# A change to a kernel

A Trainium2 kernel in raw Bass. Each change is traced through the code before it is run; then its result is given, and at the end why.

## The inputs

From the reference program:

~~~python
D_MODEL = 1024
BATCH = 1
SEQ = 1024
DEPTH = 1
DEC_BATCH = 1
DEC_SEQ = 32
PAST_LEN = 256
CHUNK = 64
GLA_HEADS = 4
GLA_DK = 128
GLA_DV = 128
GLA_RANK = 16
GLA_TAU = 16.0
SWA_HEADS = 8
SWA_KV_HEADS = 2
SWA_GROUP = SWA_HEADS // SWA_KV_HEADS
SWA_HD = 64
WINDOW = 128
SWA_BAND = WINDOW // CHUNK
ROPE_DIM = SWA_HD // 4
ROPE_THETA = 500000.0
MEM_TOKENS = 256
MEM_HEADS = 4
MEM_HD = 128
D_FF = 2816
CONV_W = 3
N_BRANCH = 3
ALPHA = (2 * DEPTH) ** 0.25
BETA = (8 * DEPTH) ** -0.25
LN_EPS = 1e-5
IN_SIZES = (GLA_HEADS * GLA_DK, GLA_HEADS * GLA_DK, GLA_HEADS * GLA_DV, GLA_HEADS * GLA_DV, GLA_RANK,
            SWA_HEADS * SWA_HD, SWA_KV_HEADS * SWA_HD, SWA_KV_HEADS * SWA_HD,
            MEM_HEADS * MEM_HD, N_BRANCH * D_MODEL)
IN_COLS = sum(IN_SIZES)
SPLIT_AT = tuple(int(c) for c in np.cumsum(IN_SIZES)[:-1])
kernel_name = "hybrid_gla_swa_mem_convffn_step"
_drawn_inputs = setup_inputs
def setup_inputs(seed: int = 0) -> dict:
    key = jax.random.key(seed)
    ks = iter(jax.random.split(key, 32))
    def nrm(shape, scale):
        return jax.random.normal(next(ks), shape, jnp.float32) * scale
    L, D, F = DEPTH, D_MODEL, D_FF
    return {
        "x_prompt": nrm((BATCH, SEQ, D), 1.0),
        "x_sample": nrm((DEC_BATCH, DEC_SEQ, D), 1.0),
        "cache_swa_k": nrm((L, DEC_BATCH, WINDOW, SWA_KV_HEADS, SWA_HD), 1.0),
        "cache_swa_v": nrm((L, DEC_BATCH, WINDOW, SWA_KV_HEADS, SWA_HD), 1.0),
        "state_gla": nrm((L, DEC_BATCH, GLA_HEADS, GLA_DK, GLA_DV), 1.0),
        "cache_mem_k": nrm((L, DEC_BATCH, MEM_TOKENS, MEM_HEADS, MEM_HD), 1.0),
        "cache_mem_v": nrm((L, DEC_BATCH, MEM_TOKENS, MEM_HEADS, MEM_HD), 1.0),
        "cache_ffn_conv": nrm((L, DEC_BATCH, CONV_W - 1, 2 * F), 1.0),
        "mem_prompt": nrm((BATCH, MEM_TOKENS, D), 1.0),
        "ln1_g": 1.0 + nrm((L, D), 0.02),
        "ln1_b": nrm((L, D), 0.02),
        "ln2_g": 1.0 + nrm((L, D), 0.02),
        "ln2_b": nrm((L, D), 0.02),
        "w_in": nrm((L, D, IN_COLS), D ** -0.5),
        "b_gate": nrm((L, N_BRANCH * D), 0.02),
        "w_gla_a2": nrm((L, GLA_RANK, GLA_HEADS * GLA_DK), GLA_RANK ** -0.5),
        "b_gla_a": nrm((L, GLA_HEADS * GLA_DK), 0.1),
        "gla_norm_g": 1.0 + nrm((L, GLA_DV), 0.02),
        "swa_sinks": nrm((L, SWA_HEADS), 0.5),
        "w_mem_kv": nrm((L, D, 2 * MEM_HEADS * MEM_HD), D ** -0.5),
        "w_br_gla": nrm((L, GLA_HEADS * GLA_DV, D), (GLA_HEADS * GLA_DV) ** -0.5),
        "w_br_swa": nrm((L, SWA_HEADS * SWA_HD, D), (SWA_HEADS * SWA_HD) ** -0.5),
        "w_br_mem": nrm((L, MEM_HEADS * MEM_HD, D), (MEM_HEADS * MEM_HD) ** -0.5),
        "w_o": nrm((L, D, D), D ** -0.5 * BETA),
        "w_up": nrm((L, D, 2 * F), D ** -0.5),
        "conv_w": nrm((L, CONV_W, 2 * F), CONV_W ** -0.5),
        "conv_b": nrm((L, 2 * F), 0.02),
        "w_down": nrm((L, F, D), F ** -0.5 * BETA),
    }
def setup_inputs(seed=0):
    import zlib
    import numpy as np
    out = dict(_drawn_inputs(seed))
    spreads = {}
    factors = {'ln1_g': 2.713,
     'ln1_b': 2.78,
     'ln2_g': 22.515,
     'ln2_b': 23.098,
     'b_gate': 8.0,
     'gla_norm_g': 24.195,
     'swa_sinks': 200.0,
     'conv_b': 6.538,
     'cache_mem_k': 3.519,
     'w_br_swa': 8.0}
    for name, (base, spread) in spreads.items():
        noise = np.random.default_rng([zlib.crc32(name.encode()), seed]).standard_normal(out[name].shape)
        drawn = base * np.exp(spread * noise) if base else spread * noise
        out[name] = __import__('jax').numpy.asarray(drawn.astype(out[name].dtype))
    for name, factor in factors.items():
        out[name] = (out[name] * factor).astype(out[name].dtype)
    return out
~~~

## The kernel

This version passes the check below. Parts that the changes do not touch are left out, as marked.

~~~python
from contextlib import ExitStack
import numpy as np
import concourse.bass as bass
from concourse import mybir
F32 = mybir.dt.float32
F32R = mybir.dt.float32r
I32 = mybir.dt.int32
ALU = mybir.AluOpType
ACT = mybir.ActivationFunctionType
AX_X = mybir.AxisListType.X
P = 128
D = 1024
KD = D // P
SEQ, DEC = 1024, 32
GAP = 2
SAMPLE = SEQ + GAP
TT = SAMPLE + DEC
GROUPS = ((0, 352), (352, 352), (704, TT - 704))
GW = GROUPS[2][1]
NT = SEQ // P
# ... lines 21 to 28 left out
H = 4
BLK = 64
RANK = 16
DFF = 2816
NF = DFF // P
MEM = 256
PAST = 256
ROPE_DIM, ROPE_THETA, SWA_HD = 16, 500000.0, 64
# ... lines 37 to 46 left out
T_ATT = 32
# ... lines 48 to 50 left out
T_WO = 70
T_FFN = 78
PW0, PW1, PBG, PW2, PCB, PGN, PHI = 0, NF * 2, NF * 4, NF * 4 + 24, NF * 6 + 24, NF * 8 + 24, NF * 8 + 25
NPRM = PHI + NF * 4
def shape_constants():
# ... lines 56 to 63 left out
    half = ROPE_DIM // 2
# ... lines 65 to 82 left out
class Arena:
    def __init__(self, nc, base, size):
        self.nc, self.at, self.end = nc, base, base + size
    def take(self, name, shape, dtype):
        size = int(np.prod(shape[1:])) * 4
        t = self.nc.alloc_sbuf_tensor_at(name, shape, dtype, offset=self.at)
        self.at += align(size)
        assert self.at <= self.end, (name, self.at - self.end)
        return t
class Semaphores:
    def __init__(self, sem):
        self.w_split_hi, self.w_split_lo = map(sem, ("w_split_hi", "w_split_lo"))
# ... lines 95 to 101 stand in the diff
        self.ga_staged, self.v_staged, self.la_mm = map(sem, ("ga_staged", "v_staged", "la_mm"))
        self.abs_done, self.expabs_done, self.ln1p_done = map(sem, ("abs_done", "expabs_done", "ln1p_done"))
        self.la_ready, self.b_mm, self.b_copied = map(sem, ("la_ready", "b_mm", "b_copied"))
        self.epos_ready, self.eneg_ready, self.decay_ready = map(sem, ("epos_ready", "eneg_ready", "decay_ready"))
        self.diff_ready, self.etail_ready, self.qdec_ready = map(sem, ("diff_ready", "etail_ready", "qdec_ready"))
# ... lines 107 to 125 left out
        self.oh_split, self.ol_split, self.y_mm, self.part_done = map(sem, ("oh_split", "ol_split", "y_mm", "part_done"))
        self.acc_add, self.acc_ready, self.mix_hi_done = map(sem, ("acc_add", "acc_ready", "mix_hi_done"))
# ... lines 128 to 145 left out
def program(nc, I, O, ctx):
    sem = lambda name: ctx.enter_context(nc.semaphore(name))
    X_BYTES, Z_BYTES, B_BYTES, RING_BYTES = 2 * KD * TT * 4, 16 * TT * 4, 12 * TT * 4, 6 * 4096
    X_AT = align(nc.sbuf_base)
    Z_AT = X_AT + X_BYTES
    B_AT = Z_AT + Z_BYTES
    R_AT = B_AT + B_BYTES
    S_AT = R_AT + RING_BYTES
    at = nc.alloc_sbuf_tensor_at
    act_hi = at("act_hi", [P, KD, TT], F32R, offset=X_AT)
    act_lo = at("act_lo", [P, KD, TT], F32R, offset=X_AT + KD * TT * 4)
# ... lines 157 to 162 left out
    w_raw = [ring.take(f"w_raw{i}", [P, KD, P], F32) for i in range(2)]
# ... lines 164 to 171 left out
    X0 = 9 * D * 4
    x_rows = at("x_rows", [P, 9, D], F32, offset=B_AT)
    up0 = Arena(nc, B_AT + X0, B_BYTES - X0)
    wa2 = up0.take("wa2", [33, 512], F32)
# ... lines 176 to 183 stand in the diff
    S_b = up0.take("S_b", [P, H, P], F32)
    prow = [at(f"prow{i}", [P, P], F32, offset=Z_AT + 512 * i) for i in range(3)]
    g = Arena(nc, B_AT, X0)
# ... lines 187 to 241 left out
    ks_s = a.take("ks_s", [P, P + DEC], F32)
    mk_s = at("mk_s", [P, 2, 512], F32, offset=Z_AT + 8 * TT * 4)
# ... lines 244 to 246 left out
    k_out_s = xs.take("k_out_s", [DEC, P], F32)
    v_out_s = xs.take("v_out_s", [DEC, P], F32)
    spare = Arena(nc, Z_AT + 8 * TT * 4, 4 * TT * 4)
# ... lines 250 to 256 stand in the diff
    ln_mv = [n.take(f"ln_mv{i}", [P, 2], F32) for i in range(2)]
    ln_sd = [n.take(f"ln_sd{i}", [P, 1], F32) for i in range(2)]
    ln_rs = [n.take(f"ln_rs{i}", [P, 1], F32) for i in range(2)]
    ROWS_AT = n.at
    rows = [n.take(f"rows{i}", [P, D], F32) for i in range(2)]
    ln_g = n.take("ln_g", [P, D], F32)
    LNB_AT = n.at
    ln_b = n.take("ln_b", [P, D], F32)
    x_free = at("x_free", [P, 2 * KD, TT], F32, offset=X_AT)
# ... lines 266 to 301 left out
    psum = ctx.enter_context(nc.psum_tensor("banks", [P, 8, 512], F32))
    bank = lambda b: psum[:, b, :]
# ... lines 304 to 311 left out
    w_o = I["w_o"].rearrange("l (k p) c -> p (l k) c", p=P)
# ... lines 313 to 318 left out
    PS_GA, PS_GATE_A, PS_ATT, PS_MEM, PS_GATE_B, PS_END = 48, 51, 99, 129, 133, 157
    q = Semaphores(sem)
    w_landed = [sem(f"w_landed{i}") for i in range(2)]
    x_landed = [sem(f"x_landed{i}") for i in range(6)]
# ... lines 323 to 327 left out
    X_GROUP = (0, 1, 2, 3, 3, 4, 4, 5, 5)
    def tile_of(turn, slot):
        return turn * 2 + slot
    def tok(t):
        return (SAMPLE, DEC) if isinstance(t, int) and t == NT else (t * P, P)
# ... lines 333 to 335 left out
    LN2_POOL = (0, 1, 2, 3, 4, 6)
    LN2_BANKS = (4, 6, 4, 4, 6, 4, 0, 2, 4)
    LAST = NF - 1
    ND = 6 * 11
    X_ORDER = tuple((0, j) for j in (0, 1, 2, 6, 3, 4, 5)) + tuple((1, j) for j in range(NA))
    X0, H0 = 9, 9 + len(X_ORDER)
    A0, D0 = T_FFN, T_FFN
    KEPT = 16 * 9
    def wo_at(t):
        return TT - P if t == NT else t * P
    def mix_bank(p):
        return 4 - 2 * (p % 2)
# ... lines 348 to 352 left out
    def a_count(c, j):
        return FIRST_ORDER.index(j) + 1 if isinstance(c, int) and c == 0 else c * NA + (ORDER.index(j) + 1)
    def raw_count(c, par):
        if par:
            return 64 if isinstance(c, int) and c < 2 else c * 32 + 32
        return 32 * (A0 // 2 + 1) if isinstance(c, int) and c < 2 else c * 16 + 32 * (A0 // 2 + 1)
    def wait_raw(engine, c, par):
        if par:
            engine.wait_ge(raw_b_landed, raw_count(c, par))
        else:
            for half in range(2):
                engine.wait_ge(w_landed[half], raw_count(c, par))
# ... lines 365 to 381 left out
    def _(sp):
        def load(turn, slot, halves):
            if not (isinstance(turn, int) and turn == 0):
                sp.wait_ge(q.w_split_lo, tile_of(turn, slot) - 1)
            for dst, src in halves:
                sp.dma_start(dst, src).then_inc(w_landed[slot], 16)
# ... lines 388 to 392 left out
        def flat(slot, i, n):
            return w_raw[slot][:, 4 * i:4 * i + 4, :].rearrange("p k c -> p (k c)")
        sp.dma_start(ident[:, :], I["c_ident"]).then_inc(q.consts, 16)
        for t in range(9):
            if t < NT:
                sp.dma_start(x_rows[:, t, :], I["x_prompt"][0, t * P:(t + 1) * P, :]).then_inc(x_landed[X_GROUP[t]], 16)
            else:
                sp.dma_start(x_rows[0:DEC, t, :], I["x_sample"][0]).then_inc(x_landed[X_GROUP[t]], 16)
# ... lines 401 to 411 left out
            if t == 5:
                cols(0, 1, w_in, C_GQ + P)
# ... lines 414 to 421 stand in the diff
                cols(i, j, w_in, i * 256 + C_GQ + j * P)
        def gate_loop(turn0, chunk0, n, staging, stored0):
            for j in range(2):
                cols(turn0, j, w_in, C_GL + (chunk0 + j) * P)
            def stores(i):
                for j in range(2):
                    for s, (c, w) in enumerate(GROUPS):
                        sp.wait_ge(q.proj_free, stored0 + i * 6 + 3 * j + s + 1)
                        sp.dma_start(gates[bass.ds(i * 2 + chunk0 + j, 1), :, c:c + w].rearrange("a p c -> p (a c)"),
# ... lines 431 to 436 left out
        last = gate_loop(T_GATE_A // 2, 0, 8, gate_st, PS_GATE_A)
# ... lines 438 to 459 left out
        for h in range(2):
            with sp.Fori(0, 2) as i:
                for j in range(2):
                    load(i + (T_MEM // 2 + 2 * h), j, [(flat(j, s, 512), w_kv[:, bass.ds(i * 4 + 2 * j + s, 1), 512 * h:512 * h + 512]
                                                        .rearrange("p k c -> p (k c)")) for s in range(2)])
        last = gate_loop(T_GATE_B // 2, 16, 4, gate_st2, PS_GATE_B)
        def merge_tile(turn, slot, br, mp):
            dst = w_raw[slot][:, :, :].rearrange("p k c -> p (k c)").rearrange("p (k c) -> p k c", k=4)
            c = bass.ds(mp * 256, 256)
            if br == 0:
                load(turn, slot, [(dst[64 * s:64 * s + 64], w_br_swa[s, :, :, c]) for s in range(2)])
            else:
# ... lines 472 to 478 stand in the diff
        for s in range(3):
            sp.wait_ge(gate_stored[s], 16 * 24)
# ... lines 481 to 486 stand in the diff
                sp.dma_start(gate_in[j][:, :], gates[GATE_OF[k % 3] * KD + k // 3 * 2 + j]).then_inc(gate_landed[j], 16)
# ... lines 488 to 497 stand in the diff
                sp.dma_start(rows[p % 2][:, :], I["x_prompt"][0, t * P:(t + 1) * P, :]).then_inc(x_landed[p % 2], 16)
            else:
                sp.dma_start(rows[p % 2][P - DEC:P, :], I["x_sample"][0]).then_inc(x_landed[p % 2], 16)
        for p in range(2):
# ... lines 502 to 509 stand in the diff
                    sp.dma_start(raw4(par, half, i),
                                 w_up[:, 4 * i:4 * i + 4, bass.ds(c * P + half * DFF, P)]).then_inc(raw_b_landed if par else w_landed[half], 16)
        sp.wait_ge(q.w_split_lo, T_FFN)
# ... lines 513 to 530 left out
        def store_h(c):
            sp.wait_ge(q.hmul_done, c + 1)
            sp.dma_start(h_keep[:, bass.ds(c, 1), :].rearrange("p f c -> p (f c)"), conv[1][:, :]).then_inc(q.kept, 16)
# ... lines 534 to 542 left out
        def down(q_):
            g, mh, k2 = passes(q_)
            dst = w_raw[q_ % 2][:, :, :].rearrange("p (s k) c -> p s (k c)", s=2)
            if q_ >= 2:
                sp.wait_ge(q.w_split_lo, D0 + q_ - 1)
            for s in range(2):
                sp.dma_start(dst[:, s, :], w_down[:, 2 * k2 + s, 512 * mh:512 * mh + 512]).then_inc(w_landed[q_ % 2], 16)
# ... lines 550 to 570 left out
        for q_ in range(4, ND):
# ... lines 572 to 574 left out
            if q_ == 5:
                sp.wait_ge(q.kept, KEPT + 16 * NF)
                sp.wait_ge(q.u_edged, 6 * NF)
# ... lines 578 to 586 left out
            if q_ == 9:
                sp.wait_ge(q.prod_mm[1], NF * NA)
                sp.wait_ge(q.combined[1], 3 * NF)
                sp.dma_start(ln_g[:, :], I["ln2_g"].to_broadcast([P, D])).then_inc(q.ln_consts, 16)
                sp.dma_start(ln_b[:, :], I["ln2_b"].to_broadcast([P, D])).then_inc(q.ln_consts, 16)
# ... lines 592 to 594 left out
        for t in range(6, 9):
# ... lines 596 to 601 left out
            else:
                sp.dma_start(O["y_sample"][0], y_rows[t][0:DEC, :]).then_inc(y_stored, 16)
        sp.wait_ge(y_stored, 16 * 4)
# ... lines 605 to 611 stand in the diff
            pool.tensor_copy(ga_s[:, 0:w], ga_T[:, bass.ds(c, w)]).then_inc(q.ga_staged, 1)
            pool.wait_ge(q.v_turned, t)
            pool.tensor_copy(v_s[:, :, 0:w], z[:, 8:12, bass.ds(c, w)]).then_inc(q.v_staged, 1)
            pool.wait_ge(q.erec_ready, t + 1)
            pool.wait_ge(q.gla_out, t)
            pool.tensor_tensor(silu[:, :, 0:w], z[:, 12:16, bass.ds(c, w)], er[:, :, 0:w], ALU.mult).then_inc(q.silu_ready, 1)
        pool.wait_ge(q.proj_free, PS_GATE_A)
        gla_stage(0)
        with pool.Fori(1, NT) as t:
            gla_stage(t)
        pool.wait_ge(q.state_end, NT)
        pool.dma_start(O["p_gla"][0, 0].rearrange("h k v -> k h v"), S_a[:, :, :]).then_inc(q.st_state, 16)
        pool.dma_start(S_b[:, :, :], I["state_gla"][0, 0].rearrange("h k v -> k h v")).then_inc(q.state_in, 16)
        gla_stage(NT)
        pool.wait_ge(q.state_mid, NT + 1)
        pool.dma_start(O["s_gla"][0, 0].rearrange("h k v -> k h v"), S_a[:, :, :]).then_inc(q.st_state, 16)
# ... lines 628 to 633 left out
        def att_stage(t, b):
# ... lines 635 to 644 left out
            pool.tensor_copy(vs[b][:, 0:w], z[:, 9, bass.ds(c, w)]).then_inc(q.staged, 1)
        pool.wait_ge(q.rope_done, 15)
        pool.wait_ge(q.proj_free, PS_MEM)
# ... lines 648 to 650 left out
        pool.wait_ge(q.proj_free, PS_MEM + 2)
        pool.dma_start(O["p_mem_k"][0, 0].rearrange("(t p) h d -> p t (h d)", p=P), mk_rows[:, :, :]).then_inc(q.st_memk, 16)
        pool.wait_ge(q.proj_free, PS_MEM + 4)
        pool.dma_start(O["p_mem_v"][0, 0].rearrange("(t p) h d -> p t (h d)", p=P), mv[0][:, :, :]).then_inc(q.st_memv, 16)
        pool.dma_start(O["s_swa_k"][0, 0, 0:P - DEC], I["cache_swa_k"][0, 0, DEC:P]).then_inc(q.stored, 16)
        pool.dma_start(O["s_swa_v"][0, 0, 0:P - DEC], I["cache_swa_v"][0, 0, DEC:P]).then_inc(q.stored, 16)
# ... lines 657 to 675 left out
        def a_sums12(c, par, sums=a_sum):
# ... lines 677 to 685 left out
        def a_sums43(c, par, sums=a_sum):
# ... lines 687 to 734 left out
    def _(pe):
# ... lines 736 to 739 left out
        def dense(out, hi, lo, c, w, ready=None):
            for k in range(KD):
                if ready is not None:
                    pe.wait_ge(ready, k + 1)
                last = product(out, hi[:, k, :], lo[:, k, :], act_hi[:, k, c:c + w], act_lo[:, k, c:c + w],
                               k == 0, k == KD - 1)
            return last
        def tile_start(turn, slot):
            pe.wait_ge(q.w_split_lo, tile_of(turn, slot) + 1)
        def proj_slice(s, par, slot, gi):
            c, w = GROUPS[gi]
            if not (isinstance(s, int) and s < 2):
                pe.wait_ge(q.proj_free, s - 1)
            dense(bank(par)[:, 0:w], w_hi[slot], w_lo[slot], c, w).then_inc(q.proj_done, 1)
# ... lines 754 to 758 left out
        for t in range(9):
            w = tok(t)[1]
            pe.wait_ge(x_landed[X_GROUP[t]], 16 * X_GROUP.count(X_GROUP[t]))
# ... lines 762 to 773 left out
        for r, (n, c) in enumerate(((112, 0), (89, 112), (88, 201))):
            last = pe.transpose(bank(6)[:, c:c + n], prow[r][0:n, :], ident[0:n, 0:n])
        last.then_inc(q.prm_turned, 1)
        pe.wait_ge(q.x_lo_done, 9)
        proj_slice(2, 0, 0, 2)
        proj_tile(0, 1, 3, 1)
        with pe.Fori(1, 8) as i:
            proj_tile(i, 0, i * 6, 0)
            proj_tile(i, 1, i * 6 + 3, 1)
# ... lines 783 to 789 stand in the diff
            pe.matmul(bank(2)[0:w, :], ga_s[:, 0:w], wa2[:, :], start=True, stop=True).then_inc(q.la_mm, 1)
            fill(0)
# ... lines 792 to 803 left out
            pe.wait_ge(q.qdec_ready, t + 1)
# ... lines 805 to 824 left out
            for h in range(H):
                pe.matmul(bank4(6)[:, h, 0:w], v_tok[0:w, h, :], att[0:w, h, 0:w], start=(h == 0), stop=False,
                          skip_group_check=True)
# ... lines 828 to 833 left out
            if len(blocks) == 2:
                c, n = blocks[1]
                pe.wait_ge(q.state_mid, t + 1)
                for h in range(H):
                    last = pe.matmul(bank4(6)[:, h, c:c + n], s_out[:, h, :], q_dec[:, h, c:c + n], start=False,
                                     stop=True, skip_group_check=True)
                last.then_inc(q.o_mm, 1)
                for h in range(H):
                    last = pe.matmul(bank4(7)[:, h, :], kt_tok[c:c + n, h, :], v_tok[c:c + n, h, :], start=True, stop=True)
                last.then_inc(q.dsb_mm, 1)
# ... lines 844 to 861 stand in the diff
        pe.wait_ge(q.proj_free, PS_MEM)
        for k in range(15):
            c, (g0, w) = ROPE_CHUNKS[k // 3], GROUPS[k % 3]
            if k >= 2:
                pe.wait_ge(q.rope_sin, k - 1)
            pe.matmul(bank(2 + k % 2)[:, 0:w], turn[:, :], z[:, c, g0:g0 + w], start=True, stop=True).then_inc(q.rope_mm, 1)
# ... lines 868 to 874 left out
        for h in range(2):
            for k2 in range(4):
# ... lines 877 to 879 left out
                for t in range(2):
                    if k2 == 0:
                        pe.wait_ge(q.proj_free, PS_MEM + 2 * h + t - 1)
# ... lines 883 to 886 left out
                    if k2 == 3:
                        last.then_inc(q.proj_done, 1)
                    elif k2 < 3 and t == 1:
                        last.then_inc(q.mem_used, 1)
            if h == 0:
                pe.wait_ge(q.proj_free, PS_MEM + 2)
# ... lines 893 to 1042 left out
        def block_product(c, par, s, j, first=False):
# ... lines 1044 to 1094 left out
        for q_ in range(ND):
# ... lines 1096 to 1099 left out
            pe.wait_ge(q.w_split_lo, D0 + q_ + 1)
            if h_of(q_):
                pe.wait_ge(q.x_lo_done, H0 + h_of(q_)[0] + 1)
            if k2 == 0:
                if q_ == 0:
                    pe.wait_ge(q.snapped[0], 4 * NF)
                    pe.wait_ge(q.combined[0], 3 * NF)
                if q_ == 11:
                    pe.wait_ge(q.snapped[1], 4 * NF)
                    pe.wait_ge(q.combined[1], 3 * NF)
# ... lines 1110 to 1132 left out
    def _(act):
        def split_hi(turn, slot, dst=None, used=None):
            if used is not None:
                act.wait_ge(*used)
            act.wait_ge(w_landed[slot], (turn + 1) * 32)
            dst = w_hi[slot] if dst is None else dst
            act.activation(dst[:, :, :], w_raw[slot][:, :, :], ACT.Copy).then_inc(q.w_split_hi, 1)
        for t in range(9):
            c, w = tok(t)
            act.wait_ge(q.rows_turned, t + 1)
            act.activation(act_hi[:, :, c:c + w], pair8(2 + 2 * (t % 2))[:, :, 0:w], ACT.Copy).then_inc(q.x_hi_done, 1)
            if t in (1, 6):
# ... lines 1145 to 1166 stand in the diff
            if not (isinstance(stored, int) and stored == 0):
                act.wait_ge(gate_stored[gi], stored * 16)
            act.activation(staging[gi][:, 0:w], bank(par)[:, 0:w], ACT.Copy).then_inc(q.proj_free, 1)
        def gla_tile(t, fill):
            c, w = tok(t)
            blocks = w // min(w, BLK)
            bl = w // blocks
            act.wait_ge(q.la_mm, t + 1)
            act.activation(sp_a[0:w, :], bank(2)[0:w, :], ACT.Abs).then_inc(q.abs_done, 1)
            act.wait_ge(q.abs_done, t + 1)
            act.activation(sp_a[0:w, :], sp_a[0:w, :], ACT.Exp, scale=-1.0).then_inc(q.expabs_done, 1)
            act.wait_ge(q.expabs_done, t + 1)
            act.activation(sp_l[0:w, :], sp_a[0:w, :], ACT.Ln, bias=1.0).then_inc(q.ln1p_done, 1)
            fill(0)
            act.wait_ge(q.b_mm, t + 1)
            act.wait_ge(q.silu_ready, t)
            act.activation(b_s[:, :, 0:w], bank4(3)[:, :, 0:w], ACT.Copy).then_inc(q.b_copied, 1)
            act.wait_ge(q.o_normed, t)
            act.activation(e_p[:, :, 0:w], bank4(3)[:, :, 0:w], ACT.Exp).then_inc(q.epos_ready, 1)
            act.activation(e_n[:, :, 0:w], bank4(3)[:, :, 0:w], ACT.Exp, scale=-1.0).then_inc(q.eneg_ready, 1)
            act.wait_ge(q.state_end, t)
            act.activation(decay[:, :, 0:blocks], bank4(3)[:, :, bl - 1:w:bl], ACT.Exp).then_inc(q.decay_ready, 1)
            fill(1)
            act.wait_ge(q.diff_ready, t + 1)
            act.activation(e_t[:, :, 0:w], e_t[:, :, 0:w], ACT.Exp).then_inc(q.etail_ready, 1)
            act.activation(er[:, :, 0:w], z[:, 12:16, bass.ds(c, w)], ACT.Exp, scale=-1.0).then_inc(q.er_ready, 1)
            act.wait_ge(q.v_turned, t + 1)
            act.wait_ge(q.dsb_mm, t)
            act.activation(v_tok[0:w, :, :], bank4(4)[0:w, :, :], ACT.Copy).then_inc(q.vtok_ready, 1)
            fill(2)
            fill(3)
            fill(4)
            act.wait_ge(q.o_mm, t + 1)
            act.activation(osq4[:, :, 0:w], bank4(6)[:, :, 0:w], ACT.Square).then_inc(q.osq_ready, 1)
            fill(5)
            act.wait_ge(q.rms_mm, t + 1)
            act.activation(lnms4[:, :, 0:w], bank4(3)[:, :, 0:w], ACT.Ln, bias=eps[:, 0:1]).then_inc(q.lnms_done, 1)
            act.wait_ge(q.lnms_done, t + 1)
            act.activation(rstd4[:, :, 0:w], lnms4[:, :, 0:w], ACT.Exp, scale=-0.5).then_inc(q.rstd_ready, 1)
        def gate_slice(t, k):
            gate_out(t * 6 + (PS_GATE_A + k), (PS_GATE_A + k) % 2, k % 3, gate_st, t * 2 + k // 3)
            if k % 3 == 2:
# ... lines 1209 to 1219 stand in the diff
        for t in range(2):
            act.wait_ge(q.mem_turned, t + 1)
            act.activation(mem_hi[:, :, t * P:(t + 1) * P], pair8(4 + 2 * t), ACT.Copy).then_inc(q.mem_hi_done, 1)
        for k in range(8):
            if k % 4 == 3:
                for t in range(2):
                    s = PS_MEM + 2 * (k // 4) + t
                    dst = mk_rows if k < 4 else mv[0]
                    act.wait_ge(q.proj_done, s + 1)
                    act.activation(dst[:, t, :], bank(s % 2), ACT.Copy).then_inc(q.proj_free, 1)
                split_hi((T_MEM + k + 2) // 2, k % 2)
                if k == 3:
                    act.wait_ge(q.mk_turned, 1)
                    act.activation(mkT[0][:, :, :].rearrange("p h (t c) -> p (h t) c", t=2), pair8(4), ACT.Copy).then_inc(q.mk_ready, 1)
# ... lines 1234 to 1245 left out
        def probs_out(k, w):
            act.wait_ge(q.prob_turned, k + 1)
            act.wait_ge(q.pv_mm, k)
            act.activation(prob_T[:, 4:8, 0:w], pair8(4)[:, 4:8, 0:w], ACT.Copy).then_inc(q.pT_act, 1)
        def values_out(k, r, c, w):
# ... lines 1251 to 1255 left out
            act.activation(dst, src, ACT.Copy).then_inc(q.o_evac, 1)
        def turned_values(t, b, w):
# ... lines 1258 to 1260 left out
            act.activation(vt[b][0:w, :], bank(7)[0:w, 0:P], ACT.Copy).then_inc(q.vt_ready, 1)
# ... lines 1262 to 1264 left out
        def att_steps(i, last):
            if last:
                act.wait_ge(q.sample_turned, 1)
                act.activation(mkT[1][:, :, :].rearrange("p h (t c) -> p (h t) c", t=2), pair8(4), ACT.Copy)
                act.activation(ks_s[:, 0:P], bank(7)[:, P:2 * P], ACT.Copy).then_inc(q.sample_ready, 1)
# ... lines 1270 to 1289 left out
        for r in range(3):
            k = 3 * NT + r
            probs_out(k, DEC)
            values_out(k, r, SAMPLE, DEC)
            if r == 0:
                exp_unit(k + 2, None, 2, k % 2, DEC, 2 * P)
        def merge_tile(i, k):
            for j in range(2):
                act.wait_ge(gate_landed[j], i * 96 + 16 * (k + 1))
                col = PBG + GATE_OF[k % 3] * KD + i * 4 + 2 * (k // 3) + j
                act.activation(gate_in[j][:, :], gate_in[j][:, :], ACT.Sigmoid, bias=prm[:, col:col + 1]).then_inc(q.gate_sig, 1)
# ... lines 1301 to 1308 stand in the diff
                act.wait_ge(q.stored, 16 * 6)
            act.activation(act_hi[:, bass.ds(mm, 1), :], mix_acc[:, bass.ds(mm, 1), :], ACT.Copy).then_inc(q.mix_hi_done, 1)
# ... lines 1311 to 1313 left out
        for gi in range(3):
            act.wait_ge(gate_stored[gi], 16 * 24)
        for br, zc in enumerate((0, 4, 12)):
            for c, w in GROUPS:
                act.activation(o_hi[:, 4 * br:4 * br + 4, c:c + w], z[:, zc:zc + 4, c:c + w], ACT.Copy).then_inc(q.oh_split, 1)
            if br == 0:
                act.wait_ge(q.k_turned, 1)
                act.activation(k_out[:, :], bank(4)[:, 0:P], ACT.Copy)
                act.activation(k_out_s[:, :], bank(4)[0:DEC, P:2 * P], ACT.Copy).then_inc(q.k_out_ready, 1)
                merge_tile(0, 0)
        for k in range(6):
            if k:
                merge_tile(0, k)
            split_hi((T_MERGE + k + 2) // 2, k % 2, used=(q.y_mm, 6 * (k + 1)))
        for k in range(6):
            merge_tile(1, k)
            if k < 4:
                split_hi((T_MERGE + k + 8) // 2, k % 2, used=(q.y_mm, 36 + 6 * (k + 1)))
        act.wait_ge(q.y_mm, 60)
        wo_split(0)
        wo_split(1)
# ... lines 1335 to 1346 stand in the diff
        def x1_out(p):
            c, w = tok(TILES[p])
            act.wait_ge(q.x1_turned, p + 1)
            act.activation(x1_cols(c, w), pair8(6)[:, :, P - w:P], ACT.Copy).then_inc(q.x1_acc_done, 1)
        def a_split(c, par, j, sums=a_sum):
            first = isinstance(c, int) and c == 0
# ... lines 1353 to 1367 left out
            act.activation(a_hi[j][:, :, :], src, ACT.Copy).then_inc(q.a_hi_done, 1)
        def x_split(s, j):
# ... lines 1370 to 1376 left out
            act.activation(xs_hi[s][j], src, ACT.Copy).then_inc(q.x_hi_done, 1)
# ... lines 1378 to 1461 left out
        def window(c, par, last=False):
# ... lines 1463 to 1482 left out
            c21_out(c, par, 0)
            tap(c, par, 0)
            c21_out(c, par, 1)
            a_split(c + 1, nxt, 6)
        def d_split(q_):
            act.wait_ge(w_landed[q_ % 2], 32 * (A0 // 2 + NF // 2 + q_ // 2 + 1))
            if q_ >= 2:
                act.wait_ge(q.d_mm, q_ - 1)
            else:
                act.wait_ge(q.prod_mm[1], LAST * NA + 1 + q_)
            act.activation(w_hi[q_ % 2][:, :, :], w_raw[q_ % 2][:, :, :], ACT.Copy).then_inc(q.w_split_hi, 1)
        def h_split(n_, g, k2):
# ... lines 1495 to 1498 left out
            elif g == 1:
                act.wait_ge(q.prod_mm[1], NF * NA)
                act.wait_ge(q.combined[1], 3 * NF)
            else:
                act.wait_ge(q.d_mm, 22)
            act.activation(h_hi[g % 2][:, 2 * k2:2 * k2 + 2, 0:w], h_raw[n_ % 2][:, :, 0:w], ACT.Copy).then_inc(q.x_hi_done, 1)
# ... lines 1505 to 1523 left out
        for q_ in range(2, ND):
# ... lines 1525 to 1528 left out
            if q_ == 18:
                act.wait_ge(q.tails_turned, 1)
                for s in range(2):
                    act.activation(tails_T[s][:, :], bank(0)[0:88, s * P:(s + 1) * P], ACT.Copy).then_inc(q.tails_ready, 1)
# ... lines 1533 to 1545 left out
    def _(dve):
        def split_lo(turn, slot, src=None, dst=None):
            src = w_hi[slot] if src is None else src
            dst = w_lo[slot] if dst is None else dst
            dve.wait_ge(q.w_split_hi, tile_of(turn, slot) + 1)
            dve.tensor_tensor(dst[:, :, :], w_raw[slot][:, :, :], src[:, :, :].bitcast(F32), ALU.subtract).then_inc(q.w_split_lo, 1)
# ... lines 1552 to 1556 left out
        dve.memset(ga_T[:, :], 0.0).then_inc(q.cleared, 1)
        dve.wait_ge(q.cleared, 1)
        dve.memset(ga_T[32:33, :], 1.0).then_inc(q.cleared, 1)
        for t in range(9):
            c, w = tok(t)
            dve.wait_ge(q.x_hi_done, t + 1)
            dve.tensor_tensor(act_lo[:, :, c:c + w], pair8(2 + 2 * (t % 2))[:, :, 0:w], act_hi[:, :, c:c + w].bitcast(F32),
                              ALU.subtract).then_inc(q.x_lo_done, 1)
            if t in (1, 6):
                split_lo(0, t // 6)
# ... lines 1567 to 1577 stand in the diff
            bl = w // blocks
            dve.wait_ge(q.ln1p_done, t + 1)
            dve.wait_ge(q.rstd_ready, t)
            dve.scalar_tensor_tensor(la[0:w, :], bank(2)[0:w, :], 0.0, sp_l[0:w, :], ALU.min, ALU.subtract).then_inc(q.la_ready, 1)
# ... lines 1582 to 1586 left out
            dve.tensor_tensor(dd, bb[:, :, bl - 1:bl].to_broadcast([P, H * blocks, bl]), bb, ALU.subtract).then_inc(q.diff_ready, 1)
            dve.wait_ge(q.epos_ready, t + 1)
            dve.wait_ge(q.o_mm, t)
            dve.scalar_tensor_tensor(q_dec[:, :, 0:w], z[:, 0:4, bass.ds(c, w)], GLA_SCALE, e_p[:, :, 0:w], ALU.mult, ALU.mult)\
                .then_inc(q.qdec_ready, 1)
            dve.wait_ge(q.eneg_ready, t + 1)
            dve.tensor_tensor(k_inv[:, :, 0:w], z[:, 4:8, bass.ds(c, w)], e_n[:, :, 0:w], ALU.mult).then_inc(q.kinv_ready, 1)
            dve.wait_ge(q.etail_ready, t + 1)
            dve.tensor_tensor(k_tail[:, :, 0:w], z[:, 4:8, bass.ds(c, w)], e_t[:, :, 0:w], ALU.mult).then_inc(q.ktail_ready, 1)
# ... lines 1596 to 1614 left out
            if blocks == 2:
                dve.wait_ge(q.dsb_mm, t + 1)
                dve.wait_ge(q.state_mid, t + 1)
                for h in range(H):
                    last = dve.scalar_tensor_tensor(S_a[:, h, :], S_b[:, h, :], decay[:, h, 1:2], bank4(7)[:, h, :], ALU.mult, ALU.add)
# ... lines 1620 to 1622 left out
                .then_inc(q.o_normed, 1)
            dve.wait_ge(q.o_normed, t + 1)
            dve.wait_ge(q.silu_ready, t + 1)
# ... lines 1626 to 1637 stand in the diff
            c, (g0, w) = ROPE_CHUNKS[k // 3], GROUPS[k % 3]
            dve.wait_ge(q.rope_mm, k + 1)
            dve.tensor_tensor(rope_t[k % 2][:, 0:w], bank(2 + k % 2)[:, 0:w], sin[:, g0:g0 + w], ALU.mult).then_inc(q.rope_sin, 1)
# ... lines 1641 to 1644 left out
        for t in range(2):
            dve.wait_ge(q.mem_hi_done, t + 1)
            dve.tensor_tensor(mem_lo[:, :, t * P:(t + 1) * P], pair8(4 + 2 * t), mem_hi[:, :, t * P:(t + 1) * P].bitcast(F32),
                              ALU.subtract).then_inc(q.mem_lo_done, 1)
# ... lines 1649 to 1688 left out
        dve.wait_ge(q.proj_done, PS_GATE_B)
# ... lines 1690 to 1711 left out
        for r in range(3):
# ... lines 1713 to 1716 left out
            if r == 0:
                max_unit(k + 2, None, 2, k % 2, DEC, 2 * P, None)
        def branch_lo(place):
            br, (c, w) = place // 3, GROUPS[place % 3]
            zc = (0, 4, 12)[br]
            dve.wait_ge(q.oh_split, place + 1)
            dve.tensor_tensor(z_lo[:, zc:zc + 4, c:c + w], z[:, zc:zc + 4, c:c + w],
                              o_hi[:, 4 * br:4 * br + 4, c:c + w].bitcast(F32), ALU.subtract).then_inc(q.ol_split, 1)
        for place in range(3):
# ... lines 1726 to 1733 stand in the diff
            dve.tensor_tensor(act_lo[:, chunk, :], mix_acc[:, chunk, :], act_hi[:, chunk, :].bitcast(F32), ALU.subtract)\
                .then_inc(q.mix_ready, 1)
        def merge_tile(i, k, first):
            pair, br = k // 3, k % 3
            for j in range(2):
                mm = i * 4 + (2 * pair + j)
                dve.wait_ge(q.gate_sig, i * 12 + (2 * k + j + 1))
                for gi, (c, w) in enumerate(GROUPS):
# ... lines 1742 to 1744 left out
                    dve.wait_ge(q.y_mm, y + 1)
                    src = bank((6 * k + 3 * j + gi) % 4)[:, 0:w]
                    if br == 0:
                        dve.tensor_tensor(total, src, gate, ALU.mult).then_inc(q.part_done, 1)
# ... lines 1749 to 1751 left out
                    p = part[(3 * j + gi) % 4][:, 0:w]
                    dve.tensor_tensor(p, src, gate, ALU.mult).then_inc(q.part_done, 1)
                    dve.wait_ge(q.part_done, y + 1)
                    adds = i * 20 + 10 * pair
                    if br == 2:
                        dve.wait_ge(q.acc_add, adds + 6)
                    done = dve.tensor_tensor(total, total, p, ALU.add)
                    if br == 2 and gi == 2:
# ... lines 1760 to 1765 stand in the diff
        for k in range(6):
            merge_tile(0, k, True)
            split_lo((T_MERGE + k + 2) // 2, k % 2)
        for k in range(6):
# ... lines 1770 to 1783 stand in the diff
            last.then_inc(q.stats_done, 1)
            dve.wait_ge(q.stats_done, lt + 1)
            dve.bn_aggr(ln_mv[b][0:w, :], ln_st[b][0:w, :, :]).then_inc(q.aggr_done, 1)
        def gain(lt, b, w, buf, src, consts):
            dve.wait_ge(q.aggr_done, lt + 1)
            dve.wait_ge(q.ln_consts, consts)
            dve.scalar_tensor_tensor(buf, src, ln_mv[b][0:w, 0:1], ln_g[0:w, :], ALU.subtract, ALU.mult).then_inc(q.scaled, 1)
# ... lines 1791 to 1799 left out
        def ln1_stats(p):
            buf, b = rows[p % 2], mix_bank(p)
            dve.wait_ge(q.out_mm, p + 1)
            dve.wait_ge(x_landed[p % 2], 16 * (p // 2 + 2))
# ... lines 1804 to 1816 left out
        def a_low(c, par, j, sums=a_sum):
            dve.wait_ge(q.a_hi_done, a_count(c, j))
            src = raw4(par, j // 6, int(j > 0)) if j in (0, 3, 6) else sums[{1: 0, 2: 1, 5: 0, 4: 1}[j]]
            dve.tensor_tensor(a_lo[j][:, :, :], src, a_hi[j][:, :, :].bitcast(F32), ALU.subtract).then_inc(q.a_lo_done, 1)
        def x_sum(s, j):
            b11, b12, b21, b22 = (x1_block(s, kh, ch) for kh in range(2) for ch in range(2))
            d = xs_sum[s]
            if j == 1:
                dve.wait_ge(q.x1_acc_done, (4, 9)[s])
                dve.tensor_tensor(d[1], b12, b11, ALU.subtract).then_inc(q.x_summed, 1)
            if j == 2:
                dve.wait_ge(q.x_summed, 4 * s + 1)
                dve.tensor_tensor(d[2], b22, d[1], ALU.subtract).then_inc(q.x_summed, 1)
# ... lines 1830 to 1917 left out
        for par in range(2):
# ... lines 1919 to 1926 left out
        def window(c, par, last=False):
# ... lines 1928 to 2002 left out
        for q_ in range(2, ND):
# ... lines 2004 to 2043 left out
~~~

## The check

Each version is built for the chip and then run in the instruction-level simulator with its race detector on. The run must end, and the outputs must be finite and agree with the reference within bounds. A version can fail by a data race, a semaphore race, a deadlock, NaN or inf, wrong values, a read of memory that it has not written, or a refusal by the build. The simulator fills memory that was never written with NaN and refuses most reads of bytes that still belong to an earlier tile.

## Change 1, to the kernel above

~~~diff
--- before.py
+++ after.py
@@ -95,7 +95,7 @@
         self.consts, self.params, self.gla_consts = map(sem, ("consts", "params", "gla_consts"))
         self.att_consts, self.mem_in, self.ln_consts = map(sem, ("att_consts", "mem_in", "ln_consts"))
         self.sample_in, self.state_in = map(sem, ("sample_in", "state_in"))
-        self.zeroed, self.prm_turned, self.prm_ready = map(sem, ("zeroed", "prm_turned", "prm_ready"))
+        self.prm_turned, self.prm_ready = map(sem, ("prm_turned", "prm_ready"))
         self.rows_turned, self.x_hi_done, self.x_lo_done = map(sem, ("rows_turned", "x_hi_done", "x_lo_done"))
         self.wga_split_hi, self.wga_ready = map(sem, ("wga_split_hi", "wga_ready"))
         self.proj_done, self.proj_free = map(sem, ("proj_done", "proj_free"))
@@ -176,8 +176,7 @@
     cumsum = up0.take("cumsum", [P, P], F32)
     causal = up0.take("causal", [P, P], I32)
     wga = up0.take("wga", [P, KD, RANK], F32)
-    wga_hi = up0.take("wga_hi", [P, KD, RANK], F32R)
-    wga_lo = up0.take("wga_lo", [P, KD, RANK], F32R)
+    wga_split = up0.take("wga_split", [P, KD, 2, RANK], F32R)
     ones = up0.take("ones", [P, P], F32)
     ga_T = up0.take("ga_T", [33, TT], F32)
     S_a = up0.take("S_a", [P, H, P], F32)
@@ -250,7 +249,11 @@
     gate_in = [spare.take(f"gate_in{i}", [P, TT], F32) for i in range(2)]
     part = [spare.take(f"part{i}", [P, GW], F32) for i in range(4)]
     wo = at("wo", [P, KD, 2, D], F32R, offset=Z_AT)
+    wo_f = at("wo_f", [P, KD, 2, D], F32, offset=Z_AT)
     wo_hi, wo_lo = wo[:, :, 0], wo[:, :, 1]
+    WO_RING = (4, 5)
+    def wo_raw(k):
+        return w_raw[k % 2][:, :, :].rearrange("p k c -> p (k c)") if k in WO_RING else wo_f[:, k, 1, :]
     N_AT = B_AT + KD * TF * 4
     n = Arena(nc, N_AT, B_BYTES - KD * TF * 4)
     ln_st = [n.take(f"ln_st{i}", [P, 2, 6], F32) for i in range(2)]
@@ -414,8 +417,8 @@
         sp.dma_start(cumsum[:, :], I["c_cumsum"]).then_inc(q.gla_consts, 16)
         sp.dma_start(causal[:, :], I["c_causal"]).then_inc(q.gla_consts, 16)
         sp.dma_start(wga[:, :, :], w_in[:, :, C_GA:C_GA + RANK]).then_inc(q.gla_consts, 16)
-        sp.wait_ge(q.zeroed, 1)
-        sp.dma_start(wa2[0:RANK, :], I["w_gla_a2"][0]).then_inc(q.gla_consts, 16)
+        for half in range(2):
+            sp.dma_start(wa2[RANK * half:RANK * (half + 1), :], I["w_gla_a2"][0]).then_inc(q.gla_consts, 16)
         sp.dma_start(wa2[32:33, :], I["b_gla_a"]).then_inc(q.gla_consts, 16)
         with sp.Fori(1, 8) as i:
             for j in range(2):
@@ -472,7 +475,10 @@
                 w = w_br_mem if br == 1 else w_br_gla
                 load(turn, slot, [(dst[:, 2 * s:2 * s + 2], w[:, 2 * s:2 * s + 2, c]) for s in range(2)])
         def wo_rows(k):
-            load((T_WO + k) // 2, k % 2, [(flat(k % 2, i, 512), w_o[:, k, 512 * i:512 * i + 512]) for i in range(2)])
+            load(T_WO // 2, k % 2, [(flat(k % 2, i, 512), w_o[:, k, 512 * i:512 * i + 512]) for i in range(2)])
+        def wo_in_place(k):
+            for i in range(2):
+                sp.dma_start(wo_f[:, k, 1, 512 * i:512 * i + 512], w_o[:, k, 512 * i:512 * i + 512]).then_inc(w_landed[k % 2], 16)
         merge_tile(T_MERGE // 2, 0, 0, 0)
         merge_tile(T_MERGE // 2, 1, 1, 0)
         last(3)
@@ -481,6 +487,10 @@
         sp.wait_ge(q.staged, NT + 1)
         sp.wait_ge(q.sample_turned, 1)
         for k in range(12):
+            if k == 11:
+                sp.wait_ge(q.y_mm, 60)
+                wo_in_place(0)
+                wo_in_place(1)
             for j in range(2):
                 if k:
                     sp.wait_ge(q.part_done, 6 * k - 3 + 3 * j)
@@ -488,10 +498,13 @@
             if k < 10:
                 merge_tile((T_MERGE + k + 2) // 2, k % 2, (k + 2) % 3, (k + 2) // 3)
             else:
-                wo_rows(k - 10)
-        for k in range(2, 6):
-            wo_rows(k)
+                wo_rows(WO_RING[k - 10])
+        sp.wait_ge(q.y_mm, 66)
+        wo_in_place(2)
+        wo_in_place(3)
         sp.wait_ge(q.y_mm, 72)
+        wo_in_place(6)
+        wo_in_place(7)
         def load_rows(p):
             t = TILES[p]
             if t < NT:
@@ -502,8 +515,6 @@
             load_rows(p)
         sp.dma_start(ln_g[:, :], I["ln1_g"].to_broadcast([P, D])).then_inc(q.ln_consts, 16)
         sp.dma_start(ln_b[:, :], I["ln1_b"].to_broadcast([P, D])).then_inc(q.ln_consts, 16)
-        for k in range(6, KD):
-            wo_rows(k)
         def raw_pair(c, par):
             for half in range(2):
                 for i in range(2):
@@ -605,7 +616,6 @@
         sp.wait_ge(y_first, 16)
     @block.gpsimd
     def _(pool):
-        pool.memset(wa2[:, :], 0.0).then_inc(q.zeroed, 1)
         def gla_stage(t):
             c, w = tok(t)
             pool.wait_ge(q.la_mm, t)
@@ -783,7 +793,12 @@
         pe.wait_ge(q.wga_ready, 1)
         for gi, (c, w) in enumerate(GROUPS):
             pe.wait_ge(q.proj_free, PS_GA + gi - 1)
-            dense(bank(gi % 2)[0:RANK, 0:w], wga_hi, wga_lo, c, w).then_inc(q.proj_done, 1)
+            for k in range(KD):
+                pe.matmul(bank(gi % 2)[0:2 * RANK, 0:w], wga_split[:, k, :, :].rearrange("p s r -> p (s r)"), act_hi[:, k, c:c + w],
+                          start=k == 0, stop=False, skip_group_check=True)
+                last = pe.matmul(bank(gi % 2)[0:RANK, 0:w], wga_split[:, k, 0, :], act_lo[:, k, c:c + w],
+                                 start=False, stop=k == KD - 1, skip_group_check=True)
+            last.then_inc(q.proj_done, 1)
         def gla_tile(t, w, s_in, s_out, fill):
             blocks = ((0, 64), (64, 64)) if w == P else ((0, w),)
             pe.wait_ge(q.ga_staged, t + 1)
@@ -844,18 +859,21 @@
             fill(5)
             pe.wait_ge(q.osq_ready, t + 1)
             pe.matmul(bank4(3)[:, :, 0:w], ones[:, :], osq4[:, :, 0:w], start=True, stop=True).then_inc(q.rms_mm, 1)
-        pe.wait_ge(q.gla_consts, 16 * 5)
+        pe.wait_ge(q.gla_consts, 16 * 6)
         def gate_slice(t, k):
             slot, gi = k // 3, k % 3
             if gi == 0:
                 tile_start(t + T_GATE_A // 2, slot)
             proj_slice(t * 6 + (PS_GATE_A + k), (PS_GATE_A + k) % 2, slot, gi)
         gla_tile(0, P, S_a, S_b, lambda k: gate_slice(0, k))
-        with pe.Fori(1, NT - 1) as t:
+        def att_slice(k):
+            if k % 3 == 0:
+                tile_start(T_ATT // 2, k // 3)
+            proj_slice(PS_ATT + k, (PS_ATT + k) % 2, k // 3, k % 3)
+        with pe.Fori(1, NT) as t:
             gla_tile(t, P, S_a, S_b, lambda k: gate_slice(t, k))
-        gla_tile(NT - 1, P, S_a, S_b, lambda k: gate_slice(NT - 1, k) if k < 3 else None)
-        gla_tile(NT, DEC, S_b, S_a, lambda k: gate_slice(NT - 1, k + 3) if k < 3 else None)
-        with pe.Fori(0, 5) as i:
+        gla_tile(NT, DEC, S_b, S_a, att_slice)
+        with pe.Fori(1, 5) as i:
             proj_tile(i + T_ATT // 2, 0, i * 6 + PS_ATT, PS_ATT % 2)
             proj_tile(i + T_ATT // 2, 1, i * 6 + (PS_ATT + 3), (PS_ATT + 3) % 2)
         pe.wait_ge(q.att_consts, 80)
@@ -1145,22 +1163,25 @@
                 split_hi(0, t // 6)
         act.wait_ge(q.prm_turned, 1)
         act.activation(prm[:, :], bank(6)[:, 0:NPRM], ACT.Copy).then_inc(q.prm_ready, 1)
+        def proj_out(s, par, chunk, gi):
+            c, w = GROUPS[gi]
+            act.wait_ge(q.proj_done, s + 1)
+            act.activation(z[:, bass.ds(chunk, 1), c:c + w].rearrange("p k c -> p (k c)"), bank(par)[:, 0:w],
+                           ACT.Copy).then_inc(q.proj_free, 1)
         def proj_tile(s, par, chunk):
-            for gi, (c, w) in enumerate(GROUPS):
-                act.wait_ge(q.proj_done, s + (gi + 1))
-                act.activation(z[:, bass.ds(chunk, 1), c:c + w].rearrange("p k c -> p (k c)"), bank((par + gi) % 2)[:, 0:w],
-                               ACT.Copy).then_inc(q.proj_free, 1)
+            for gi in range(3):
+                proj_out(s + gi, (par + gi) % 2, chunk, gi)
         act.wait_ge(q.prm_ready, 1)
+        act.wait_ge(q.gla_consts, 16 * 6)
+        act.activation(wga_split[:, :, 0, :], wga[:, :, :], ACT.Copy).then_inc(q.wga_split_hi, 1)
         with act.Fori(0, 8) as i:
             for j in range(2):
                 proj_tile(i * 6 + 3 * j, j, i * 2 + j)
                 split_hi(i + 1, j)
-        act.wait_ge(q.gla_consts, 16 * 5)
-        act.activation(wga_hi[:, :, :], wga[:, :, :], ACT.Copy).then_inc(q.wga_split_hi, 1)
         for gi, (c, w) in enumerate(GROUPS):
             s = PS_GA + gi
             act.wait_ge(q.proj_done, s + 1)
-            act.activation(ga_T[0:RANK, c:c + w], bank(gi % 2)[0:RANK, 0:w], ACT.Copy).then_inc(q.proj_free, 1)
+            act.activation(ga_T[0:2 * RANK, c:c + w], bank(gi % 2)[0:2 * RANK, 0:w], ACT.Copy).then_inc(q.proj_free, 1)
         def gate_out(s, par, gi, staging, stored):
             w = GROUPS[gi][1]
             act.wait_ge(q.proj_done, s + 1)
@@ -1209,11 +1230,16 @@
                 split_hi(t + (T_GATE_A // 2 + 1), k // 3)
         act.preload_act_table_set("natural_log_exp_and_others")
         gla_tile(0, lambda k: gate_slice(0, k))
-        with act.Fori(1, NT - 1) as t:
+        def att_slice(k):
+            if k % 3 == 2:
+                act.wait_ge(q.qdec_ready, NT + 1)
+            proj_out(PS_ATT + k, (PS_ATT + k) % 2, k // 3, k % 3)
+            if k % 3 == 2:
+                split_hi(T_ATT // 2 + 1, k // 3)
+        with act.Fori(1, NT) as t:
             gla_tile(t, lambda k: gate_slice(t, k))
-        gla_tile(NT - 1, lambda k: gate_slice(NT - 1, k) if k < 3 else None)
-        gla_tile(NT, lambda k: gate_slice(NT - 1, k + 3) if k < 3 else None)
-        with act.Fori(0, 5) as i:
+        gla_tile(NT, att_slice)
+        with act.Fori(1, 5) as i:
             for j in range(2):
                 proj_tile(i * 6 + (PS_ATT + 3 * j), (PS_ATT + 3 * j) % 2, i * 2 + j)
                 split_hi(i + (T_ATT // 2 + 1), j)
@@ -1301,8 +1327,8 @@
                 if k % 3 == 0 and (i, k) != (0, 0):
                     mix_out(i * 4 + (2 * (k // 3) - 2 + j))
         def wo_split(k):
-            act.wait_ge(w_landed[k % 2], ((T_WO + k) // 2 + 1) * 32)
-            act.activation(wo_hi[:, k, :], w_raw[k % 2][:, :, :].rearrange("p k c -> p (k c)"), ACT.Copy).then_inc(q.w_split_hi, 1)
+            act.wait_ge(w_landed[k % 2], (T_WO // 2 + (2, 3, 3, 4)[k // 2]) * 32)
+            act.activation(wo_hi[:, k, :], wo_raw(k), ACT.Copy).then_inc(q.w_split_hi, 1)
         def mix_out(mm):
             act.wait_ge(q.acc_ready, mm + 1)
             if isinstance(mm, int) and mm == KD - 1:
@@ -1335,12 +1361,15 @@
         act.wait_ge(q.y_mm, 66)
         wo_split(2)
         wo_split(3)
+        act.wait_ge(q.part_done, 72)
+        act.wait_ge(q.acc_ready, KD)
+        wo_split(4)
         mix_out(6)
+        wo_split(5)
         mix_out(7)
         act.wait_ge(q.y_mm, 72)
-        act.wait_ge(q.part_done, 72)
-        for k in range(4, KD):
-            wo_split(k)
+        wo_split(6)
+        wo_split(7)
         def ln_sd_step(b, w, lt):
             act.wait_ge(q.aggr_done, lt + 1)
             act.activation(ln_sd[b][0:w, :], ln_mv[b][0:w, 1:2], ACT.Sqrt, bias=eps[0:w, 0:1]).then_inc(q.sd_done, 1)
@@ -1567,11 +1596,11 @@
         dve.wait_ge(q.params, 16 * 7)
         dve.tensor_scalar(neg_sink[:, :], sink[:, :], -1.0, None, ALU.mult)
         dve.memset(att[:, :, :], 0.0)
+        dve.wait_ge(q.wga_split_hi, 1)
+        dve.tensor_tensor(wga_split[:, :, 1, :], wga[:, :, :], wga_split[:, :, 0, :].bitcast(F32), ALU.subtract).then_inc(q.wga_ready, 1)
         with dve.Fori(0, 8) as i:
             for j in range(2):
                 split_lo(i + 1, j)
-        dve.wait_ge(q.wga_split_hi, 1)
-        dve.tensor_tensor(wga_lo[:, :, :], wga[:, :, :], wga_hi[:, :, :].bitcast(F32), ALU.subtract).then_inc(q.wga_ready, 1)
         def gla_tile(t, split):
             c, w = tok(t)
             blocks = w // min(w, BLK)
@@ -1626,12 +1655,11 @@
             dve.tensor_tensor(z[:, 12:16, bass.ds(c, w)], k_inv[:, :, 0:w], silu[:, :, 0:w], ALU.mult).then_inc(q.gla_out, 1)
         dve.wait_ge(q.prm_ready, 1)
         gla_tile(0, lambda j: split_lo(T_GATE_A // 2 + 1, j))
-        with dve.Fori(1, NT - 1) as t:
+        with dve.Fori(1, NT) as t:
             gla_tile(t, lambda j: split_lo(t + (T_GATE_A // 2 + 1), j))
-        gla_tile(NT - 1, lambda j: split_lo(T_ATT // 2, 0) if j == 0 else None)
-        gla_tile(NT, lambda j: split_lo(T_ATT // 2, 1) if j == 1 else None)
+        gla_tile(NT, lambda j: split_lo(T_ATT // 2 + 1, j))
         dve.memset(kpad[:, 0:P], 0.0)
-        with dve.Fori(0, 5) as i:
+        with dve.Fori(1, 5) as i:
             for j in range(2):
                 split_lo(i + (T_ATT // 2 + 1), j)
         for k in range(15):
@@ -1726,8 +1754,7 @@
             branch_lo(place)
         def wo_split(k):
             dve.wait_ge(q.w_split_hi, T_WO + k + 1)
-            dve.tensor_tensor(wo_lo[:, k, :], w_raw[k % 2][:, :, :].rearrange("p k c -> p (k c)"), wo_hi[:, k, :].bitcast(F32),
-                              ALU.subtract).then_inc(q.w_split_lo, 1)
+            dve.tensor_tensor(wo_lo[:, k, :], wo_raw(k), wo_hi[:, k, :].bitcast(F32), ALU.subtract).then_inc(q.w_split_lo, 1)
         def mix_lo(mm):
             dve.wait_ge(q.mix_hi_done, mm + 1)
             chunk = bass.ds(mm, 1)
@@ -1760,6 +1787,8 @@
                         done.then_inc(q.acc_ready, 1)
                     else:
                         done.then_inc(q.acc_add, 1)
+                    if (i, k) == (1, 5) and (j, gi) in ((0, 0), (0, 2), (1, 2)):
+                        wo_split((0, 1, 2)[j + gi // 2])
             if k % 3 == 0 and not (first and k == 0):
                 for j in range(2):
                     mix_lo(i * 4 + (2 * pair - 2 + j))
@@ -1770,14 +1799,13 @@
             merge_tile(1, k, False)
             if k < 4:
                 split_lo((T_MERGE + k + 8) // 2, k % 2)
-            if k == 4:
-                wo_split(0)
-                wo_split(1)
+        wo_split(3)
+        wo_split(4)
         mix_lo(6)
-        wo_split(2)
+        wo_split(5)
         mix_lo(7)
-        for k in range(3, KD):
-            wo_split(k)
+        wo_split(6)
+        wo_split(7)
         def stats(lt, b, w, halves):
             for s in range(2):
                 last = dve.bn_stats(ln_st[b][0:w, s, :], halves[s])
~~~

### Trace

1. Hunks in order.
 - `zeroed` goes away, and `wga_hi`/`wga_lo` become `wga_split` [P,8,2,16] (512+512 bytes to 1024).
 - `wo_f` aliases `wo`. `wo_raw(k)` is the ring slot for k=4,5 and the lo half of `wo` otherwise.
 - SP loads `w_gla_a2` twice, into partitions 0:16 and 16:32 of `wa2`.
 - SP loads w_o rows 4,5 through the ring and rows 0,1,2,3,6,7 in place, all on `w_landed[k % 2]`.
 - Pool's memset of `wa2` is removed.
 - PE makes a 32-row GA product, waits `gla_consts` 96, and runs attention slices 0..5 inside `gla_tile(NT)`.
 - ACT gains `proj_out`, an early wga split, 32-row `ga_T` copies, `att_slice` and a new `wo_split` order.
 - DVE moves the wga subtract, the splits and `wo_split`.

2. GA values. For each k, rows 0:16 get hi·act_hi + hi·act_lo, and rows 16:32 get lo·act_hi. `wa2` holds the same weights in both halves, so `ga_s` times `wa2` sums the three terms, and row 32 adds the bias. The start matmul covers rows 0:32 of one bank and sets that quadrant's bits on columns 0:w. The 16-row matmul with `start=False` then adds, as the Trainium skill's PSUM page states for one quadrant. Values hold.

3. Is `wa2` fully written without the memset? Rows 0:16, 16:32 and 32 come by DMA. The constants shown are cumsum, causal, wga, two halves and bias, which is six: 96. PE waits 96. ACT waits 96 before reading `wga`, and DVE reads after `wga_split_hi`. All 33 rows are covered.

4. Can the early ACT wait for 96 block? Those DMAs stand before SP's `Fori(1, 8)`, and the turn 0 loads carry no wait. ACT issues `wga_split_hi` before its loop, so DVE's wait ahead of its own loop is met. `ga_T` memsets precede `wga_ready` on DVE, then PE, then ACT through `proj_done`. No cycle in the printed lines.

5. Attention slices in tile NT. Gate slices end at 51+48 = 99 = `PS_ATT`. Gate turns are 8..15, and their splits at t=7 produce turn 16 = `T_ATT // 2`. Tile NT uses turn 16 and splits turn 17; `Fori(1, 5)` resumes at turn 17. Counts agree.

6. Does ACT overwrite GLA queries in z chunks 0,1? Slices k=0,1,3,4 write columns 0..703, read by prompt tiles 0..5, whose `q_dec` precedes `o_mm` values ACT already waited on. Slices 2 and 5 write 704..1057, needed by the last prompt tiles and the sample. There `act.wait_ge(q.qdec_ready, NT + 1)` stands first. `q_dec` needs `epos_ready`, which ACT issued before `fill(2)`. SP's lines around the turn 17 load are left out; the order there is not decidable.

7. Bytes for `wo`. Row k sits at 8192k from Z_AT, with lo at +4096. Chunks 0..3 end at 16928, 4..7 at 33856; gates and parts span 33856..about 48000; chunks 12..15 start at 50784. Rows 0,1 end at 16384 (after `y_mm` 60), 2,3 at 32768 (after 66), and 6,7 are loaded after 72. ACT writes rows 4,5 after `part_done` 72 and `acc_ready` 8, which close the gate and part reads. These agree with branch order 0,1,2 for merge tiles 9,10,11. No data overlap found here.

8. Deadlock in the last merge tile? DVE stops in tile 11 after (0,0) for `w_split_hi` 71. ACT reaches `wo_split(0)` after both tile-11 gates, whose loads need only `part_done` 63 and 66. DVE then waits 72 after (0,2) and 73 after (1,2); ACT gives those before it waits `part_done` 72. Row 2 needs only `y_mm` 66. `acc_ready` 8 is issued before DVE's `wo_split(2)`. No cycle.

9. Totals of `w_landed`. Turns 0..34 give 35·32 = 1120 per slot. Slot 0 then receives rows 4, 0, 2, 6, and slot 1 receives 1, 5, 3, 7. ACT waits 37·32 = 1184 for rows 0,1, 38·32 = 1216 for 2..5, and 39·32 = 1248 for 6,7. The totals are right if nothing later adds before a wait passes. Is that held?

10. Previously every increment passed through `load`, whose `sp.wait_ge(q.w_split_lo, tile_of(turn, slot) - 1)` ordered a slot's next DMA after the previous wait on that slot. `wo_in_place` has no such wait. Take merge tile 11, number 69, slot 1. SP issues its load at k=9. ACT consumes it in `split_hi(34, 1, used=(q.y_mm, 60))`, which waits `y_mm` 60 and then `w_landed[1]` ≥ 1120. SP passes `part_done` 57 and 60, `w_split_lo` 69 (tile 68 only), then `y_mm` 60, and issues `wo_in_place(1)` on `w_landed[1]`.

11. Does any of those imply that ACT passed 1120? `part_done` 60 needs tile 9's gates, which ACT signs before this `split_hi`. `w_split_lo` 69 comes from tile 68, also before it. `y_mm` 60 is tile 9 on PE, which needs no tile-69 weights. So row 1's 32 increments are unordered with the wait for 1120: part of tile 69's load plus part of row 1's can meet it.

12. Could queue order close it? The Trainium skill's DMA page says completion is not FIFO per issuing engine and warns of two in-flight DMAs sharing a semaphore. The unchanged kernel gives its x loads six semaphores, grouped by `X_GROUP`, and each PE wait there covers a group's full count.

13. The same happens again. Rows 2,3 are issued after `y_mm` 66, which needs tile-10 products only, while ACT may still wait 1184 for rows 0,1. Rows 6,7 follow `y_mm` 72, whose bank reuse reaches DVE only about as far as row 0, while ACT may still wait 1216.

14. Weighing. Values, bytes and cycles close on the printed lines. The in-place loads drop the split wait, and `w_landed` becomes a counter that different DMAs can satisfy. The first instance is row 1 against tile 69. On ordinary timing the earlier load has landed, so numbers would likely be right, but the detector looks at order. A semaphore race is forecast; the remaining doubt is whether the detector treats one queue's increments as ordered.

Verdict before the run: it fails with a semaphore race (chance of passing: 36 in 100).

### Result

The version failed with a semaphore race.

~~~text
SemaphoreRace: SP (I-774) increments semaphore 236:w_landed1 from 1120 to 1136 and is not ordered after Activation (I-9375)'s wait for it >= 1120, which can be met by SP (I-762) (incremented it to 1104), SP (I-763) (incremented it to 1120) and also by SP (I-763) (incremented it to 1120) and this update: on hardware the wait may pass after either.
~~~

## Trying a fix

Steps 10 and 11 found this. In the message, I-762 and I-763 are tile 69's two halves, ending at 1120; I-774 is the first half of `wo_in_place(1)`, 1120 to 1136; I-9375 is the wait in `split_hi(34, 1)`. Step 13's two repeats need the same cure: SP must see the earlier increments land before it adds more.

~~~diff
--- before.py
+++ after.py
@@ -478,4 +478,5 @@
             load(T_WO // 2, k % 2, [(flat(k % 2, i, 512), w_o[:, k, 512 * i:512 * i + 512]) for i in range(2)])
         def wo_in_place(k):
+            sp.wait_ge(w_landed[k % 2], (T_WO // 2 + (1, 0, 2, 2, 0, 0, 3, 3)[k]) * 32)
             for i in range(2):
                 sp.dma_start(wo_f[:, k, 1, 512 * i:512 * i + 512], w_o[:, k, 512 * i:512 * i + 512]).then_inc(w_landed[k % 2], 16)
~~~

Each in-place pair now follows everything issued earlier on its semaphore: 1152 and 1120 for rows 0 and 1, 1184 for rows 2 and 3, 1216 for rows 6 and 7. So its increments are ordered after those that the pending Activation wait counts. SP waits only for DMAs it has already issued, so no cycle arises. Totals and bytes are unchanged. The remaining doubt is a second fault of the large change, in left-out lines, that the first one hid. Chance of passing: 82 in 100.

The patched version passed the check.

The run confirms that the printed orders pass together; no run tested rows 2, 3, 6 and 7 alone, and the patched version was not run on a chip. The patch cures the fault. "SP must see the earlier increments land" was too strict: for row 1, a wait for `w_split_lo` 70 would order its increments after the Activation wait instead (not run). Row 0's wait for 1152 is more than needed: `load` had already waited for `w_split_lo` 69. Given up is overlap between an in-place pair and earlier loads on its semaphore; SP's later gate loads also stand behind these waits. The in-place loads stay.

## Why change 1 failed

An increment must be ordered after an earlier wait that it could help to meet, or after the increments which that wait counted. The message names the first order as missing; the patch supplies the second. Before the change, w_o rows came through `load`, whose wait for `tile_of(turn, slot) - 1` proved that the slot's earlier wait had passed.

A chip can be harmed: the Trainium skill's DMA page reports stale reads when two in-flight DMAs share a semaphore, so ACT could split partly old weights (not run).

The trace in hindsight. The forecast was right. Steps 10 and 11 decided it. One false phrase, step 10: "every increment passed through `load`". `raw_pair` and `down` also increment `w_landed` directly; the w_o and tile loads are the ones that went through `load`. Recounted and right: 1120, 1184, 1216, 1248, and the byte ranges of step 7. Step 14's doubt is settled: the detector does not treat one queue's increments as ordered. Step 13's two further races, rows 2,3 and rows 6,7, stay not run; the patched version has neither, since SP first waits on the same semaphore for 1184 and 1216. Step 6 left SP's unseen order open.

To carry over. When a DMA load leaves a helper that waited for the slot's earlier consumer but keeps its semaphore, check for each earlier wait on that semaphore whether something the issuer waited for proves that the wait has passed, or that the increments it counted have landed; otherwise let the issuer wait for that count first, or give the load its own semaphore.
